# A change to a kernel

A Trainium2 kernel in raw Bass. Each change is traced through the code before it is run; then its result is given, and at the end why.

## The inputs

From the reference program:

~~~python
D_MODEL = 1024
BATCH = 1
SEQ = 256
DEPTH = 2
EPS = 1e-6
ROPE_THETA = 10000.0
D_FF = 2816
CONV_K = 4
BLOCK = 128
D_MIX = 2 * D_MODEL
SSD_WIDTH = D_MIX // 2
SSD_HEAD_DIM = 64
SSD_HEADS = SSD_WIDTH // SSD_HEAD_DIM
SSD_GROUPS = 2
SSD_STATE = 128
SSD_CONV_DIM = SSD_WIDTH + 2 * SSD_GROUPS * SSD_STATE
SSD_CHUNK = 128
ML_WIDTH = D_MIX - SSD_WIDTH
ML_HEADS = 4
ML_V_DIM = ML_WIDTH // ML_HEADS
ML_QK_DIM = ML_V_DIM // 2
ML_CHUNK = 128
HY_SPLITS = (SSD_WIDTH, SSD_CONV_DIM, SSD_HEADS, ML_HEADS * ML_QK_DIM, ML_HEADS * ML_QK_DIM,
             ML_WIDTH, ML_WIDTH, ML_HEADS, ML_HEADS)
HY_IN = sum(HY_SPLITS)
ATT_HEAD_DIM = 64
ATT_HEADS = D_MODEL // ATT_HEAD_DIM
IDX_HEADS = ATT_HEADS // 2
IDX_DIM = ATT_HEAD_DIM
TOPK_MAX = 256
SA_SPLITS = (ATT_HEADS * ATT_HEAD_DIM, ATT_HEAD_DIM, ATT_HEAD_DIM, IDX_HEADS * IDX_DIM, IDX_DIM, IDX_HEADS)
SA_IN = sum(SA_SPLITS)
N_EVEN = (DEPTH + 1) // 2
N_ODD = DEPTH // 2
GRID_W = 64
NA_HEADS = 8
NA_HEAD_DIM = 64
def setup_inputs(seed=0):
    out = dict(first_inputs(seed))
    for name, value in second_inputs(seed + 1).items():
        if name != "x":
            out[name + "_2"] = value
    return out
def setup_inputs(seed=0):
    import zlib
    import numpy as np
    out = dict(_drawn_inputs(seed))
    spreads = {}
    factors = {'hy_conv_b': 2.89,
     'hy_d_skip': 3.611,
     'hy_igate_bias': 64.0,
     'hy_mlstm_norm': 3.438,
     'sa_q_norm': 8.0,
     'sa_k_norm': 8.0,
     'na_q_norm_2': 8.0,
     'na_k_norm_2': 8.0,
     'na_rpb_2': 5.971,
     'gla_gf_up_2': 2.669,
     'gla_gf_bias_2': 22.546,
     'gla_gb_bias_2': 43.04,
     'gla_out_norm_2': 3.886,
     'mla_cq_norm_2': 8.0,
     'mla_ckv_norm_2': 8.0,
     'mla_q_norm_2': 8.0,
     'mla_k_norm_2': 8.0,
     'ffn2_norm_2': 2.696,
     'gla_gb_up_2': 8.0}
    for name, (base, spread) in spreads.items():
        noise = np.random.default_rng([zlib.crc32(name.encode()), seed]).standard_normal(out[name].shape)
        drawn = base * np.exp(spread * noise) if base else spread * noise
        out[name] = __import__('jax').numpy.asarray(drawn.astype(out[name].dtype))
    for name, factor in factors.items():
        out[name] = (out[name] * factor).astype(out[name].dtype)
    return out
~~~

## The kernel

This version passes the check below. Parts that the changes do not touch are left out, as marked.

~~~python
from contextlib import ExitStack
import concourse.bass as bass
import numpy as np
from concourse import mybir
F32 = mybir.dt.float32
F32R = mybir.dt.float32r
BF16 = mybir.dt.bfloat16
I32 = mybir.dt.int32
ALU = mybir.AluOpType
ACT = mybir.ActivationFunctionType
AX = mybir.AxisListType
P = 128
S = 256
TT = S // P
D = 1024
KD = D // P
# ... lines 17 to 21 left out
SLOTS = 4
LEAD = 3
SLOT = 2048
LOOP = 12
COLS = 256
CHUNKS = FF // COLS
SSD_W = 1024
SSD_H = 16
SSD_G = 2
# ... lines 31 to 34 left out
ML_H = 4
# ... lines 36 to 54 left out
GRID_W, WIN_R, WIN_C = 64, 8, 16
ROWS = S // GRID_W
NA_H = 8
RPB_R, RPB_C = 2 * WIN_R - 1, 2 * WIN_C - 1
GLA_H, GLA_DK, GLA_DV, GLA_C = 4, 64, 128, 64
MLA_H, MLA_NOPE, MLA_R, MLA_DV = 4, 128, 64, 128
MLA_QK = MLA_NOPE + MLA_R
Z_NQ, Z_NK, Z_NV = 0, 512, 1024
Z_GQ, Z_GK, Z_GV, Z_GR, Z_GL = 1536, 1792, 2048, 2560, 3072
Z_CQ, Z_CKV, Z_KR, Z_GT = 3104, 3360, 3616, 3680
Z_IN = Z_GT
Z_TILES = (12, 13, 14, 0, 1, 2, 3, 10, 11, 4, 5, 6, 7, 8, 9)
Z_W = [min(COLS, Z_IN - i * COLS) for i in Z_TILES]
G_FFN, G_MIX, G_FFN1, G_MIX2, G_FFN2 = 0, 32, 48, 64, 80
G_CW, G_CB, G_SSD, G_ML, G_GLA, G_CQ, G_CKV = 96, 144, 156, 164, 172, 174, 178
# ... lines 70 to 72 left out
R_GB, R_MQ, R_MK = 256, 768, 960
N_ROW = 1152
C_ID, C_CAUS_T, C_INV = 0, 128, 256
N_EARLY = 288
C_CAUS, C_WIN, C_LE, C_GT, C_GE, C_LT = 288, 800, 864, 992, 1120, 1248
# ... lines 78 to 98 left out
    for at, m in ((C_LE, i <= j), (C_GT, i > j), (C_GE, i >= j), (C_LT, i < j)):
        c[:, at:at + P] = same & m
    half = MLA_R // 2
# ... lines 102 to 110 left out
        self.at = {}
    def __call__(self, sem, n=1):
        self.at[sem.name] = self.at.get(sem.name, 0) + n
# ... lines 114 to 116 left out
        self.next, self.uses, self.filled = 0, [0] * 4, [0] * 4
    def take(self, by_piece=False):
        b = self.next
        self.next = (b + 1) % 4
        self.uses[b] += 1
        self.filled[b] += not by_piece
        return b
# ... lines 124 to 126 left out
        self.see, self.banks, self.piece = Tally(), Banks(), 0
    def link(self, ins):
        ins.then_inc(self.step, 1)
        self.e.wait_ge(self.step, self.see(self.step))
# ... lines 131 to 133 left out
def two_blocks(nc, A, out):
    with ExitStack() as ctx:
# ... lines 136 to 140 left out
        hT = sb("hT", [P, 2, KD, S], F32R)
# ... lines 142 to 152 left out
            cst = sb("cst", [P, ML_H, ML_VA], where=m)
        with ExitStack() as m:
# ... lines 155 to 161 stand in the diff
        heads_in = sb("heads_in", [SSD_H, 2])
        gate_bias = sb("gate_bias", [GATES, 1])
        zeros = sb("zeros", [P, P], BF16)
        ones = sb("ones", [SSD_H, P])
# ... lines 166 to 168 left out
        squares = sb("squares", [P, 2048])
        sums = silu_gate[:, 0, 0:S]
        one_col = sb("one_col", [P, 1])
        root_col = sb("root_col", [P, TT])
# ... lines 173 to 175 left out
        up_parts = squares[:, 1024:2048].rearrange("p (f s) -> p f s", s=S)
        stat = sb("stat", [P, 4, 32])
# ... lines 178 to 183 stand in the diff
        with ExitStack() as m:
            later_const = sb("later_const", [P, N_CONST - N_EARLY], where=m)
            rows = sb("rows", [P, N_ROW], where=m)
            gate_up = sb("gate_up", [16, 2, 256], where=m)
        ctx.enter_context(nc.sbuf_tensor("later_room", [P, TT * SSD_W + ML_H * S], F32))
# ... lines 189 to 217 left out
        with ExitStack() as m:
            soft = sb("soft", [P, 3, TT, S], where=m)
            soft_pT = sb("soft_pT", [P, 2, 512], where=m)
            soft_m = sb("soft_m", [P, 2, 2, TT], where=m)
# ... lines 222 to 240 left out
            mix = sb("mix", [P, TT, D], where=m)
            gt = sb("gt", [P, TT, D], where=m)
# ... lines 243 to 253 left out
            brT = gated[:, :, :, :].rearrange("p q a (k s) -> p q (a k) s", s=S)
# ... lines 255 to 258 left out
            k_turned = gt[:, 0, 768:896].rearrange("p (a c) -> p a c", a=TT)
            k_squares = mix[:, 0, :]
# ... lines 261 to 275 stand in the diff
        full = [sem(f"bank_full{i}") for i in range(4)]
        taken = [sem(f"bank_taken{i}") for i in range(4)]
        piece_done = sem("piece_done")
# ... lines 279 to 283 left out
        na_score, na_biased, na_max, na_exp, na_norm = (
            sem("na_score_full"), sem("na_biased"), sem("na_max_ready"), sem("na_exp_ready"), sem("na_norm_ready"))
        na_flip, na_flipped, na_value, na_hi, na_lo = (
            sem("na_flip_full"), sem("na_flipped"), sem("na_value_full"), sem("na_out_hi"), sem("na_out_lo"))
        na_src, mla_src, c_squares, c_roots = sem("na_src"), sem("mla_src"), sem("c_squares"), sem("c_roots")
        gl_in, gl_log, gl_decays = sem("gl_in"), sem("gl_log"), sem("gl_decays")
        gla_ke, gla_qk, gla_state, go_ready, gr_ready = (
            sem("gla_ke"), sem("gla_qk"), sem("gla_state"), sem("go_ready"), sem("gr_ready"))
        gt_free, mla_max, mla_norm = sem("gt_free"), sem("mla_max"), sem("mla_norm")
# ... lines 293 to 298 left out
        acc_full, acc_taken = sem("acc_full"), sem("acc_taken")
        x_ready, hT_hi, hT_ready = sem("x_ready"), sem("hT_hi"), sem("hT_ready")
        x_squares, sums_ready, sums_full = sem("x_squares"), sem("sums_ready"), sem("sums_full")
        root_col_ready, root_row_full, root_row_ready = sem("root_col_ready"), sem("root_row_full"), sem("root_row_ready")
        gate_scaled, gate_out, up_out = sem("gate_scaled"), sem("gate_out"), sem("up_out")
        mix_ready = sem("mix_ready")
# ... lines 305 to 312 left out
        norm_src, squares_ready = sem("norm_src"), sem("squares_ready")
# ... lines 314 to 319 left out
        ident = const[:, C_ID:C_ID + P]
# ... lines 321 to 325 left out
        def bank_of(b):
            return bank[:, b, :]
        def halves(b, w=COLS):
            return bank[:, b, :].rearrange("p (a c) -> p a c", a=2)[:, :, 0:w]
        def acc2():
            return acc[:, :, :].rearrange("p (a b) c -> p a (b c)", a=TT)
# ... lines 332 to 339 left out
        def claim(t, by_piece=False):
            b = t.banks.take(by_piece)
            if t.banks.uses[b] > 1:
                t.e.wait_ge(taken[b], t.banks.uses[b] - 1)
            return b
        def filled(t):
            b = t.banks.take()
            t.e.wait_ge(full[b], t.banks.filled[b])
            return b
        def load(t, src, i=None):
# ... lines 350 to 365 left out
        def split_hi(t, n, i=None):
            if n < len(PIECES):
                size = PIECES[n]
                t.e.wait_ge(raw_in[n % SLOTS], later(16 * (n // SLOTS + 1), i, 16 * LOOP // SLOTS))
                t.e.activation(part_hi[:, n % SLOTS, 0:size], raw[:, n % SLOTS, 0:size], ACT.Copy).then_inc(hi_ready, 1)
        def split_lo(t, n, i=None):
            if n < len(PIECES):
                size = PIECES[n]
                t.e.wait_ge(hi_ready, later(n + 1, i, LOOP))
                t.e.tensor_tensor(part_lo[:, n % SLOTS, 0:size], raw[:, n % SLOTS, 0:size],
                                  part_hi[:, n % SLOTS, 0:size].bitcast(F32), ALU.subtract).then_inc(lo_ready, 1)
        def next_hi(t):
            t.piece += 1
            split_hi(t, t.piece - 1 + LEAD)
        def next_lo(t):
            t.piece += 1
            split_lo(t, t.piece - 1 + LEAD)
        def through(t):
            return SLOTS + t.piece
        def arrived(t, i=None, n=None):
            if n is None:
                n = t.piece
                t.piece += 1
            t.e.wait_ge(lo_ready, later(n + 1, i, LOOP))
            return n % SLOTS
        def slot_cols(s, part, w=COLS):
            return parts[part][:, s, 0:KD * w].rearrange("p (k c) -> p k c", k=KD)
        def slot_rows(s, part, n=D):
            return parts[part][:, s, 0:2 * n].rearrange("p (k c) -> p k c", k=2)
        PASSES = ((0, 0), (0, 1), (1, 0))
# ... lines 396 to 429 left out
        def down_tile(pe, rows_hl, moving, d, first, last):
            for g, w in PASSES:
                mm = pe.matmul(acc[:, d // 2, (d % 2) * S:(d % 2 + 1) * S], rows_hl(w)[:, d * P:(d + 1) * P], moving(g),
                               start=(first and d % 2 == 0 and g + w == 0), stop=(last and g == 1),
                               skip_group_check=True)
            return mm
# ... lines 436 to 539 left out
        def acc_is_free(t):
            t.e.wait_ge(acc_taken, 4 * t.acc_uses)
            t.e.wait_ge(root_row_ready, t.roots)
            t.acc_uses += 1
# ... lines 544 to 618 left out
        def rms_scalar(t, src, n, d):
            act = t.e
            act.wait_ge(norm_src, t.see(norm_src))
            sq = squares[:, 0:n * d]
            if len(src.shape) == 3:
                sq = sq.rearrange("p (n d) -> p n d", n=n)
            else:
                sq = sq.rearrange("p (a n d) -> p a n d", a=TT, d=d)
            act.activation(sq, src, ACT.Square).then_inc(squares_ready, 1)
            t.see(squares_ready)
        def root_vector(t, total, d, last_factor=False):
# ... lines 630 to 646 left out
            if last_factor:
# ... lines 648 to 657 stand in the diff
            y = root_vector(t, stat[:, 0, 0:n], d)
# ... lines 659 to 667 stand in the diff
                yb = y.rearrange("p (a n) -> p a n", a=TT).unsqueeze(3).to_broadcast([P, TT, n // TT, d])
            t.link(dve.tensor_tensor(src, src, yb, ALU.mult))
        def flip_tensor(t, src, n, rows_out=P, order=None):
# ... lines 671 to 698 left out
        def flip_scalar(t, dst, n, scale=None, rows_out=P):
# ... lines 700 to 710 left out
        def flip_vector(t, dst, n, scale=None, rows_out=P):
# ... lines 712 to 715 left out
        def split_flip_scalar(t, dst, n, scale=None):
# ... lines 717 to 724 left out
        def split_flip_vector(t, dst, n, scale=None, signal=True):
# ... lines 726 to 738 left out
        def project_tensor(t, widths, feature_major=False, hT_k=None, root=False):
# ... lines 740 to 762 left out
        def project_scalar(t, dsts, func=ACT.Copy):
            for dst in dsts:
                b = t.banks.take(by_piece=True)
                next_hi(t)
                t.e.wait_ge(piece_done, through(t))
                for a in range(TT):
                    ins = t.e.activation(dst[:, a, :], halves(b, dst.shape[-1])[:, a, :], func,
                                         scale=root_col[:, a:a + 1])
                ins.then_inc(taken[b], 1)
        def project_vector(t, n):
            for _ in range(n):
                t.banks.take(by_piece=True)
                next_lo(t)
# ... lines 776 to 779 left out
        def project_rows_vector(t, dsts, scale=1.0):
# ... lines 781 to 787 left out
        def down_tensor(t, actT, n, hT_k=None):
            pe = t.e
            acc_is_free(t)
            for k0 in range(0, n, 2):
                s = arrived(t)
                for d in range(KD):
                    for k in (k0, k0 + 1):
                        if hT_k and d == 0:
                            hT_k(k)
                        mm = down_tile(pe, lambda w: slot_rows(s, w)[:, k - k0, :], lambda g: actT[:, g, k, :], d, k == 0,
                                       k == n - 1)
                    if k0 == n - 2 and d in (1, 3, 5):
                        mm.then_inc(acc_full, 1)
                mm.then_inc(piece_done, 1)
# ... lines 802 to 829 left out
        def out_piece(t, actT, k0, first=False, last=False):
# ... lines 831 to 841 left out
            def evicted(b):
                return taken[b], t.banks.uses[b]
# ... lines 844 to 1154 left out
            def evicted(b):
                return taken[b], t.banks.uses[b]
# ... lines 1157 to 1247 left out
            def take():
                b = t.banks.take()
                return evicted(b)
# ... lines 1251 to 1461 left out
        def head_views(ap, at, heads, d=64):
            v = ap[:, :, at:at + heads * d].rearrange("p a (h d) -> p a h d", d=d)
            return v
# ... lines 1465 to 1468 left out
        def flip_scaled_scalar(t, dst, n, scale=1.0):
# ... lines 1470 to 1640 left out
        def evicted(t, b):
            return taken[b], t.banks.uses[b]
        def flip_banks(t, src, n, rows_out=P, order=None):
# ... lines 1644 to 1653 left out
        def gate_scalar(t, n):
            act = t.e
            b = t.banks.take(by_piece=True)
            next_hi(t)
            if n in (4, 8):
                act.wait_ge(gt_free, t.see(gt_free))
            act.wait_ge(piece_done, through(t))
            c = n % 4 * COLS
            for a in range(TT):
                ins = act.activation(gt[:, a, c:c + COLS], halves(b)[:, a, :], ACT.Tanh, scale=root_half[:, a:a + 1])
            ins.then_inc(taken[b], 1)
        def branch_tensor(t, k0):
            pe = t.e
            if k0 == 0:
                acc_is_free(t)
            s = arrived(t)
            for a in range(TT):
                for k in (k0, k0 + 1):
                    for g, w in PASSES:
                        for n in range(2):
                            mm = pe.matmul(acc[:, 2 * a + n, :], brT[:, g, k, a * P:(a + 1) * P],
                                           slot_rows(s, w)[:, k - k0, n * 512:(n + 1) * 512],
                                           start=(k == 0 and g + w == 0), stop=(k == 3 and g == 1))
# ... lines 1677 to 1682 stand in the diff
                if a == 0:
# ... lines 1684 to 1733 stand in the diff
                            mm = pe.matmul(bank[:, b, j * S + a * P:j * S + (a + 1) * P], gg[:, d, a, j * P:(j + 1) * P],
                                           late(incl, P), start=True, stop=True)
                    mm.then_inc(full[b], 1)
                    b = claim(t)
                    for a in range(TT):
# ... lines 1739 to 1748 stand in the diff
                        pe.wait_ge(na_biased, base + i - 1)
# ... lines 1750 to 1755 left out
                if 0 <= h < NA_H:
# ... lines 1757 to 1762 stand in the diff
                            mm = pe.transpose(acc[:, 2, o:o + P], soft[:, h % 3, a, st * P:(st + 1) * P], reverse)
                    mm.then_inc(na_flip, 1)
                h = i - 3
                if h >= 0:
                    pe.wait_ge(na_flipped, base + h + 1)
                    if h > 1:
                        pe.wait_ge(na_lo, base + h - 1)
                    r = lo(h)
                    for st in range(TT):
                        mm = pe.matmul(acc[r:r + 64, 3, 0:S], z[:, st, Z_NV + h * 64:Z_NV + (h + 1) * 64],
# ... lines 1773 to 1802 stand in the diff
                        .then_inc(taken[b], 1)
# ... lines 1804 to 1818 stand in the diff
                    act.wait_ge(na_flip, base + h + 1)
                    act.activation(soft_pT[:, h % 2, :], acc[:, 2, :], ACT.Copy).then_inc(na_flipped, 1)
                h = i - 3
                if h >= 0:
# ... lines 1823 to 1858 stand in the diff
                    dve.scalar_tensor_tensor(s, acc[:, i % 2, :].rearrange("p (a c) -> p a c", a=TT), 0.125,
# ... lines 1860 to 1865 stand in the diff
                    t.link(dve.reciprocal(soft_r[:, h % 2, :], soft_m[:, h % 2, 1, :]))
                    for a in range(TT):
                        ins = dve.tensor_scalar(soft[:, h % 3, a, :], soft[:, h % 3, a, :],
# ... lines 1869 to 1880 stand in the diff
            for b in range(4):
                dve.wait_ge(*evicted(t, b))
# ... lines 1883 to 1945 left out
        def gla_scalar(t, l):
# ... lines 1947 to 1953 left out
            for parity in range(2):
                b = filled(t)
                act.activation(go[:, :, parity::2, :].rearrange("p a j v -> p j a v"),
                               bank_of(b).rearrange("p (j a v) -> p j a v", j=2, a=TT), ACT.Copy).then_inc(taken[b], 1)
            act.wait_ge(*evicted(t, b))
# ... lines 1959 to 1963 left out
        def gla_vector(t, l):
# ... lines 1965 to 1971 stand in the diff
                    dve.wait_ge(full[of_half[j]], filled_to[2 * d + j])
# ... lines 1973 to 1985 left out
                dve.wait_ge(*evicted(t, of_half[c % 2]))
                dve.sem_inc(taken[of_half[1 - c % 2]], 1)
            masks = late(C_LE, 2 * P).rearrange("p (d n) -> p d n", d=2)
            for h in range(GLA_H):
                b = filled(t)
                dve.tensor_tensor(am[:, :, :, :], bank_of(b).rearrange("p (d a n) -> p d a n", d=2, a=TT),
                                  masks.unsqueeze(2).to_broadcast([P, 2, TT, P]), ALU.mult).then_inc(taken[b], 1)
# ... lines 1993 to 1999 stand in the diff
                dve.wait_ge(*b)
            y = mean_root_vector(t, TT * GLA_H, P, lambda: project_vector(t, 1))
            dve.wait_ge(gr_ready, t.see(gr_ready))
# ... lines 2003 to 2011 left out
        def mla_tensor(t, l, go_made):
# ... lines 2013 to 2020 left out
            for i in range(MLA_H + 3):
# ... lines 2022 to 2042 left out
                if h >= 0:
# ... lines 2044 to 2048 left out
                    mm.then_inc(full[b], 1)
                    values.append(evicted(t, b))
# ... lines 2051 to 2057 stand in the diff
                if i in (0, 1):
                    next_hi(t)
                if 2 <= i <= 5:
                    gate_scalar(t, 6 + i)
            for i in range(MLA_H + 3):
                if i < MLA_H:
                    b = filled(t)
                    act.wait_ge(mla_max, MLA_H * l + i + 1)
                    for a in range(TT):
                        ins = act.activation(soft[:, i % 3, a, :], bank[:, b, a * S:(a + 1) * S], ACT.Exp,
                                             bias=soft_m[:, i % 2, 0, a:a + 1], accum_out=soft_m[:, i % 2, 1, a:a + 1],
                                             scale=mla_scale[:, a * MLA_H + i:a * MLA_H + i + 1])
# ... lines 2070 to 2072 left out
                if 0 <= h < MLA_H:
                    b = filled(t)
                    act.activation(soft_pT[:, h % 2, :], bank_of(b), ACT.Copy).then_inc(taken[b], 1)
                h = i - 3
# ... lines 2077 to 2083 stand in the diff
            exps = []
            def fill(i):
# ... lines 2086 to 2091 left out
            for i in range(MLA_H + 3):
# ... lines 2093 to 2110 left out
                if h >= 0:
                    b = filled(t)
                    dve.wait_ge(flip_hi, t.see(flip_hi))
# ... lines 2114 to 2121 stand in the diff
            all_taken(t)
# ... lines 2123 to 2129 stand in the diff
                for c in range(n):
                    b = claim(t, by_piece=(c == n - 1))
                    for a in range(TT):
                        for k in range(2):
                            for p, q in PASSES:
                                mm = pe.matmul(bank[:, b, a * 256:(a + 1) * 256], brT[:, p, 2 * i + k, a * P:(a + 1) * P],
# ... lines 2136 to 2168 stand in the diff
                project_scalar(t, [z[:, :, i * COLS:i * COLS + w] for i, w in zip(Z_TILES[lo:hi], Z_W[lo:hi])])
            def written(n=1):
                act.wait_ge(*evicted(t, (t.banks.next - n) % 4))
# ... lines 2172 to 2176 left out
            for i in range(2):
                for a in range(TT):
                    o = 2 * i + a
                    ins = act.activation(squares[:, o * 256:(o + 1) * 256], z[:, a, Z_CQ + i * 256:Z_CQ + (i + 1) * 256],
                                         ACT.Square, accum_out=stat[:, 0, 24 + o:25 + o])
# ... lines 2182 to 2187 stand in the diff
            for i, n in enumerate((3, 4)):
                for c in range(n):
                    if c == n - 1:
                        b = t.banks.take(by_piece=True)
                        next_hi(t)
                        act.wait_ge(piece_done, through(t))
# ... lines 2194 to 2204 left out
            act.wait_ge(norm_src, t.see(norm_src))
            act.activation(squares[:, 0:TT * MLA_H * MLA_QK], lq[:, :, :].rearrange("p a c -> p (a c)"), ACT.Square)
            act.activation(k_squares, lk[:, :, :, :].rearrange("p a h d -> p (a h d)"), ACT.Square)
            for a in range(TT):
                ins = act.activation(kr[:, a, 0:64], z[:, a, Z_KR:Z_KR + 64], ACT.Square,
                                     accum_out=stat[:, 0, 28 + a:29 + a])
# ... lines 2211 to 2233 stand in the diff
        def c_gain(l, k):
            at = (G_CQ if k < 2 else G_CKV) + 2 * l + k % 2
            return gain[:, at:at + 1]
        def triple_vector(t, l):
# ... lines 2238 to 2244 left out
            root_vector(t, stat[:, 0, 24:28], 256)
# ... lines 2246 to 2257 stand in the diff
            for at, table in zip((R_MQ, R_MK), tables):
# ... lines 2259 to 2299 left out
            dve.tensor_tensor(kr[:, :, :].rearrange("p a (h d) -> p a h d", h=MLA_H),
# ... lines 2301 to 2324 stand in the diff
                                         ALU.mult, ALU.subtract).then_inc(taken[b], 1)
# ... lines 2326 to 2358 left out
        at = 0
# ... lines 2360 to 2364 left out
        at = 0
# ... lines 2366 to 2564 left out
~~~

## The check

Each version is built for the chip and then run in the instruction-level simulator with its race detector on. The run must end, and the outputs must be finite and agree with the reference within bounds. A version can fail by a data race, a semaphore race, a deadlock, NaN or inf, wrong values, a read of memory that it has not written, or a refusal by the build. The simulator fills memory that was never written with NaN and refuses most reads of bytes that still belong to an earlier tile.

## Change 1, to the kernel above

~~~diff
--- before.py
+++ after.py
@@ -155,7 +155,7 @@
             gain_rows = sb("gain_rows", [P, 2, P], where=m)
             rope_t = sb("rope_t", [P, 3, TT * 32], where=m)
             w_gates = sb("w_gates", [P, KD, GATES], where=m)
-        ctx.enter_context(nc.sbuf_tensor("gated_room", [P, 2048], F32))
+        gated_room = ctx.enter_context(nc.sbuf_tensor("gated_room", [P, 2048], F32))
         const = sb("const", [P, N_EARLY])
         gain = sb("gain", [P, N_GA + N_GB])
         d_skip = sb("d_skip", [P, SSD_H])
@@ -178,6 +178,8 @@
         x_tok = squares[:, :].rearrange("p (a d) -> p a d", a=TT)
         gdec = sb("gdec", [P, 2, 2, 4])
         heads4 = sb("heads4", [ML_H, 1])
+        acc = ctx.enter_context(nc.psum_tensor("acc", [P, 4, 512], F32))
+        bank = ctx.enter_context(nc.psum_tensor("bank", [P, 4, 512], F32))
         with ExitStack() as m:
             xs = sb("xs", [P, TT, SSD_W], where=m)
             mk = sb("mk", [P, ML_H, S], where=m)
@@ -261,15 +263,14 @@
             na_qT = mix[:, 1, :].rearrange("p (k s) -> p k s", s=S)
             na_kT = silu_gate[:, :, :].rearrange("p a (k s) -> p (a k) s", s=S)
             gg = z[:, :, 0:512].rearrange("p a (d n) -> p d a n", d=2)
-            ge = z[:, :, 512:1024].rearrange("p a (d n) -> p d a n", d=2)
+            ge = gated_room[:, 1024:2048].rearrange("p (d a n) -> p d a n", d=2, a=TT)
+            g_raw = acc[:, 2:4, :].rearrange("p d (a n) -> p d a n", a=TT)
             ke = mix[:, 0, :].rearrange("p (d a n) -> p d a n", d=2, a=TT)
             gst = soft[:, :, :, :].rearrange("p n a s -> p (n a s)").rearrange("p (d j n v) -> p d j n v", d=2, j=2, n=3)
             am = squares[:, 0:512].rearrange("p (d a n) -> p d a n", d=2, a=TT)
-            glT = squares[0:16, 512:1024].rearrange("p (d s) -> p d s", d=2)
+            glT = mix[0:16, 1, 0:512].rearrange("p (d s) -> p d s", d=2)
             gqT, gkT = (squares[:, n:n + 512].rearrange("p (j s) -> p j s", j=2) for n in (1024, 1536))
             a_in = squares[:, 1024:2048].rearrange("p (h a n) -> p h a n", h=GLA_H, a=TT)
-        acc = ctx.enter_context(nc.psum_tensor("acc", [P, 4, 512], F32))
-        bank = ctx.enter_context(nc.psum_tensor("bank", [P, 4, 512], F32))
         raw_in = [sem(f"raw_in{i}") for i in range(SLOTS)]
         hi_ready, lo_ready = sem("hi_ready"), sem("lo_ready")
         flip_hi = sem("flip_hi")
@@ -648,10 +649,13 @@
                 return y, w
             t.link(dve.tensor_tensor(y, y, w, ALU.mult))
             return y
-        def mean_root_vector(t, n, d, behind_sum=None):
+        def squares_wanted(t):
+            t.e.sem_inc(norm_src, 1)
+            t.see(norm_src)
+        def mean_root_vector(t, n, d, behind_sum=None, wanted=False):
             dve = t.e
-            dve.sem_inc(norm_src, 1)
-            t.see(norm_src)
+            if not wanted:
+                squares_wanted(t)
             dve.wait_ge(squares_ready, t.see(squares_ready))
             t.link(dve.tensor_reduce(stat[:, 0, 0:n], squares[:, 0:n * d].rearrange("p (n d) -> p n d", n=n), AX.X,
                                      ALU.add))
@@ -659,9 +663,9 @@
             if behind_sum:
                 behind_sum()
             return y
-        def rms_vector(t, src, n, d, behind_sum=None):
+        def rms_vector(t, src, n, d, behind_sum=None, wanted=False):
             dve = t.e
-            y = mean_root_vector(t, n, d, behind_sum)
+            y = mean_root_vector(t, n, d, behind_sum, wanted)
             if len(src.shape) == 3:
                 yb = y.unsqueeze(2).to_broadcast([P, n, d])
             else:
@@ -1677,6 +1681,21 @@
                 if k0 and a == 0:
                     mm.then_inc(acc_full, 1)
             mm.then_inc(piece_done, 1)
+        def branch_halves_tensor(t, k0):
+            pe = t.e
+            if k0 == 0:
+                acc_is_free(t)
+            s = arrived(t)
+            for n in range(2):
+                for a in range(TT):
+                    for k in (k0, k0 + 1):
+                        for g, w in PASSES:
+                            mm = pe.matmul(acc[:, 2 * n + a, :], brT[:, g, k, a * P:(a + 1) * P],
+                                           slot_rows(s, w)[:, k - k0, n * 512:(n + 1) * 512],
+                                           start=(k == 0 and g + w == 0), stop=(k == 3 and g == 1))
+                if k0 and n == 0:
+                    mm.then_inc(acc_full, 1)
+            mm.then_inc(piece_done, 1)
         def combine(t, n):
             dve = t.e
             for a in range(TT):
@@ -1684,50 +1703,40 @@
                     dve.wait_ge(acc_full, t.see(acc_full))
                 else:
                     dve.wait_ge(piece_done, through(t))
-                for h in range(2 if n == 2 and a else 1):
-                    w = D // 2 if n == 2 and a else D
-                    c = slice(h * w, (h + 1) * w)
-                    dst = gt if n else mix
-                    t.link(dve.scalar_tensor_tensor(dst[:, a, c], gt[:, a, c], 1.0, acc2()[:, a, c], ALU.add, ALU.mult))
-                    if n:
-                        ins = dve.tensor_tensor(mix[:, a, c], mix[:, a, c], gt[:, a, c], ALU.add)
-                        if n == 2 and a:
-                            ins.then_inc(mix_ready, 1)
-                        else:
-                            t.link(ins)
+                dst = gt if n else mix
+                t.link(dve.scalar_tensor_tensor(dst[:, a, :], gt[:, a, :], 1.0, acc2()[:, a, :], ALU.add, ALU.mult))
+                if n:
+                    t.link(dve.tensor_tensor(mix[:, a, :], mix[:, a, :], gt[:, a, :], ALU.add))
             dve.sem_inc(acc_taken, 4)
             t.see(acc_taken, 4)
-            if n < 2:
-                dve.sem_inc(gt_free, 1)
+            dve.sem_inc(gt_free, 1)
+        def combine_half(t, n):
+            dve = t.e
+            if n == 0:
+                dve.wait_ge(acc_full, t.see(acc_full))
+            else:
+                dve.wait_ge(piece_done, through(t))
+            c = slice(n * 512, (n + 1) * 512)
+            for a in range(TT):
+                t.link(dve.scalar_tensor_tensor(gt[:, a, c], gt[:, a, c], 1.0, acc[:, 2 * n + a, :], ALU.add, ALU.mult))
+                ins = dve.tensor_tensor(mix[:, a, c], mix[:, a, c], gt[:, a, c], ALU.add)
+                if a:
+                    ins.then_inc(mix_ready, 1)
+                else:
+                    t.link(ins)
+            dve.sem_inc(acc_taken, 2)
+            t.see(acc_taken, 2)
         def na_tensor(t, l):
             pe = t.e
             base = NA_H * l
             lo = lambda h: 64 * (h % 2)
             state = {}
             def fill(i):
-                if i == 1:
-                    b = claim(t)
-                    for d in range(2):
-                        for a in range(TT):
-                            mm = pe.transpose(bank[0:16, b, d * S + a * P:d * S + (a + 1) * P],
-                                              z[:, a, Z_GL + 16 * d:Z_GL + 16 * d + 16], ident)
-                    mm.then_inc(full[b], 1)
-                    state["low"] = evicted(t, b)
-                if i == 2:
-                    pe.wait_ge(*state["low"])
-                    for d in range(2):
-                        b = claim(t)
-                        for a in range(TT):
-                            mm = pe.matmul(bank[:, b, a * 256:(a + 1) * 256], glT[:, d, a * P:(a + 1) * P],
-                                           gate_up[:, d, :], start=True, stop=True)
-                        mm.then_inc(full[b], 1)
                 if i == 4:
                     flip_banks(t, lambda k, a: z[:, a, Z_GQ + k * P:Z_GQ + (k + 1) * P], 2)
                     flip_banks(t, lambda k, a: z[:, a, Z_GK + k * P:Z_GK + (k + 1) * P], 2)
-                if i in (7, 8):
-                    d, incl, rest = ((0, C_LE, C_GT), (1, C_GE, C_LT))[i - 7]
-                    if d == 0:
-                        pe.wait_ge(gl_decays, t.see(gl_decays))
+                if i in (8, 9):
+                    d, incl, rest = ((0, C_LE, C_GT), (1, C_GE, C_LT))[i - 8]
                     b = claim(t)
                     for j in range(2):
                         for a in range(TT):
@@ -1739,10 +1748,8 @@
                         mm = pe.matmul(bank[:, b, a * 256:(a + 1) * 256], late(rest, P), gg[:, d, a, :],
                                        start=True, stop=True)
                     mm.then_inc(full[b], 1)
-                if i in NA_GATES:
+                if i in NA_PIECES:
                     project_tensor(t, [COLS])
-            pe.wait_ge(acc_taken, 4 * t.acc_uses)
-            pe.wait_ge(root_row_ready, t.roots)
             for i in range(NA_H + 3):
                 if i < NA_H:
                     if i > 1:
@@ -1757,6 +1764,8 @@
                     pe.wait_ge(na_norm, base + h + 1)
                     if h:
                         pe.wait_ge(na_flipped, base + h)
+                    else:
+                        pe.wait_ge(gl_decays, t.see(gl_decays))
                     for st in range(TT):
                         for a in range(TT):
                             o = st * S + a * P
@@ -1773,30 +1782,22 @@
                                        soft_pT[:, h % 2, st * S:(st + 1) * S], start=(st == 0), stop=(st == TT - 1),
                                        skip_group_check=True)
                     mm.then_inc(na_value, 1)
+            project_tensor(t, [COLS])
             pe.wait_ge(na_lo, base + NA_H)
             branch_tensor(t, 0)
-        NA_GATES = (1, 3, 5, 9)
+        NA_PIECES = (1, 3, 5, 7)
         def na_scalar(t, l):
             act = t.e
             base = NA_H * l
             tau = 1.0 / 16.0
             def fill(i):
-                if i == 1:
-                    b = filled(t)
-                    act.activation(glT[:, :, :], bank[0:16, b, :].rearrange("p (d s) -> p d s", d=2), ACT.Copy)\
-                        .then_inc(taken[b], 1)
-                if i == 2:
-                    t.banks.take(), t.banks.take()
                 if i == 4:
                     b = filled(t)
                     act.activation(gqT[:, :, :], bank_of(b).rearrange("p (j s) -> p j s", j=2), ACT.Copy,
                                    scale=float(GLA_DK) ** -0.5).then_inc(taken[b], 1)
                     t.banks.take()
-                    act.wait_ge(gl_in, t.see(gl_in))
-                    t.link(act.activation(ge[:, :, :, :], ge[:, :, :, :], ACT.Exp))
-                    act.activation(ge[:, :, :, :], ge[:, :, :, :], ACT.Ln, bias=1.0).then_inc(gl_log, 1)
-                if i in (7, 8):
-                    d = i - 7
+                if i in (8, 9):
+                    d = i - 8
                     b = filled(t)
                     act.activation(ep[:, d, :, :], bank_of(b).rearrange("p (j s) -> p j s", j=2), ACT.Exp, scale=tau)
                     act.activation(em[:, d, :, :], bank_of(b).rearrange("p (j s) -> p j s", j=2), ACT.Exp, scale=-tau)\
@@ -1804,15 +1805,20 @@
                     b = filled(t)
                     act.activation(ke[:, d, :, :], bank_of(b).rearrange("p (a n) -> p a n", a=TT), ACT.Exp, scale=tau)\
                         .then_inc(taken[b], 1)
-                if i in NA_GATES:
-                    gate_scalar(t, NA_GATES.index(i))
+                if i == 1:
+                    project_scalar(t, [z[:, :, Z_TILES[14] * COLS:Z_TILES[14] * COLS + Z_W[14]]])
+                elif i in NA_PIECES:
+                    gate_scalar(t, NA_PIECES.index(i) - 1)
+            def exponential(i):
+                act.wait_ge(na_max, base + i + 1)
+                for a in range(TT):
+                    ins = act.activation(soft[:, i % 3, a, :], soft[:, i % 3, a, :], ACT.Exp,
+                                         bias=soft_m[:, i % 2, 0, a:a + 1], accum_out=soft_m[:, i % 2, 1, a:a + 1])
+                ins.then_inc(na_exp, 1)
             for i in range(NA_H + 3):
-                if i < NA_H:
-                    act.wait_ge(na_max, base + i + 1)
-                    for a in range(TT):
-                        ins = act.activation(soft[:, i % 3, a, :], soft[:, i % 3, a, :], ACT.Exp,
-                                             bias=soft_m[:, i % 2, 0, a:a + 1], accum_out=soft_m[:, i % 2, 1, a:a + 1])
-                    ins.then_inc(na_exp, 1)
+                early = i == 0 or i in NA_PIECES
+                if early:
+                    exponential(i)
                 fill(i)
                 h = i - 2
                 if 0 <= h < NA_H:
@@ -1823,36 +1829,23 @@
                     act.wait_ge(na_value, base + h + 1)
                     r = 64 * (h % 2)
                     act.activation(brT[r:r + 64, 0, h // 2, :], acc[r:r + 64, 3, 0:S], ACT.Copy).then_inc(na_hi, 1)
+                if i < NA_H and not early:
+                    exponential(i)
+            gate_scalar(t, 3)
             next_hi(t)
         def na_vector(t, l):
             dve = t.e
             base = NA_H * l
-            g3, e3 = z[:, :, 0:512], z[:, :, 512:1024]
             def fill(i):
-                if i == 1:
-                    t.banks.take()
-                if i == 2:
-                    for d in range(2):
-                        b = filled(t)
-                        bias = rows[:, R_GB + d * 256:R_GB + (d + 1) * 256]
-                        dve.tensor_tensor(gg[:, d, :, :], bank_of(b).rearrange("p (a n) -> p a n", a=TT),
-                                          bias.unsqueeze(1).to_broadcast([P, TT, 256]), ALU.add).then_inc(taken[b], 1)
-                        dve.wait_ge(taken[b], t.banks.uses[b])
-                    dve.scalar_tensor_tensor(e3, g3, -1.0, g3, ALU.mult, ALU.min).then_inc(gl_in, 1)
                 if i == 4:
                     t.banks.take()
                     b = filled(t)
                     dve.tensor_copy(gkT[:, :, :], bank_of(b).rearrange("p (j s) -> p j s", j=2)).then_inc(taken[b], 1)
-                if i == 5:
-                    dve.wait_ge(gl_log, t.see(gl_log))
-                    dve.scalar_tensor_tensor(g3, g3, 0.0, e3, ALU.min, ALU.subtract).then_inc(gl_decays, 1)
-                if i in (7, 8):
+                if i in (8, 9):
                     t.banks.take(), t.banks.take()
-                if i in NA_GATES:
+                if i in NA_PIECES:
                     project_vector(t, 1)
-                if i == 9:
-                    grow(t)
-            for i in range(NA_H + 3):
+            for i in range(NA_H + 4):
                 if i < NA_H:
                     dve.wait_ge(na_score, base + i + 1)
                     s = soft[:, i % 3, :, :]
@@ -1860,6 +1853,12 @@
                                              na_bias[:, i, :, :], ALU.mult, ALU.add).then_inc(na_biased, 1)
                     dve.wait_ge(na_biased, base + i + 1)
                     dve.tensor_reduce(soft_m[:, i % 2, 0, :], s, AX.X, ALU.max, negate=True).then_inc(na_max, 1)
+                h = i - 4
+                if h >= 0:
+                    dve.wait_ge(na_hi, base + h + 1)
+                    r = 64 * (h % 2)
+                    dve.tensor_tensor(brT[r:r + 64, 1, h // 2, :], acc[r:r + 64, 3, 0:S],
+                                      brT[r:r + 64, 0, h // 2, :].bitcast(F32), ALU.subtract).then_inc(na_lo, 1)
                 h = i - 1
                 if 0 <= h < NA_H:
                     dve.wait_ge(na_exp, base + h + 1)
@@ -1869,12 +1868,8 @@
                                                 soft_r[:, h % 2, a:a + 1], None, ALU.mult)
                     ins.then_inc(na_norm, 1)
                 fill(i)
-                h = i - 3
-                if h >= 0:
-                    dve.wait_ge(na_hi, base + h + 1)
-                    r = 64 * (h % 2)
-                    dve.tensor_tensor(brT[r:r + 64, 1, h // 2, :], acc[r:r + 64, 3, 0:S],
-                                      brT[r:r + 64, 0, h // 2, :].bitcast(F32), ALU.subtract).then_inc(na_lo, 1)
+            grow(t)
+            project_vector(t, 1)
             next_lo(t)
         def grow(t):
             dve = t.e
@@ -1965,7 +1960,6 @@
             dve = t.e
             updates = [t.banks.take() for _ in range(4)]
             filled_to = [t.banks.filled[b] for b in updates]
-            next_lo(t)
             for d in range(2):
                 of_half = updates[2 * d:2 * d + 2]
                 for j in range(2):
@@ -1993,7 +1987,9 @@
                 dve.wait_ge(*evicted(t, b))
                 t.link(dve.tensor_tensor(a_in[:, h, :, :], am[:, 0, :, :], am[:, 1, :, :], ALU.add))
             dve.sem_inc(gla_state, 1)
+            t.piece += 1
             combine(t, 0)
+            split_lo(t, t.piece - 1 + LEAD)
             project_vector(t, 1)
             outs = [evicted(t, t.banks.take()) for _ in range(2)]
             for b in outs:
@@ -2051,7 +2047,7 @@
             for k0 in (0, 2):
                 pe.wait_ge(*values[k0])
                 pe.wait_ge(*values[k0 + 1])
-                branch_tensor(t, k0)
+                branch_halves_tensor(t, k0)
         def mla_scalar(t, l):
             act = t.e
             def fill(i):
@@ -2077,7 +2073,6 @@
                 if h >= 0:
                     b = filled(t)
                     act.activation(brT[:, 0, h, :], bank[:, b, 0:S], ACT.Copy).then_inc(flip_hi, 1)
-            next_hi(t)
             next_hi(t)
         def mla_vector(t, l):
             dve = t.e
@@ -2114,8 +2109,6 @@
                     dve.tensor_tensor(brT[:, 1, h, :], bank[:, b, 0:S], brT[:, 0, h, :].bitcast(F32), ALU.subtract)\
                         .then_inc(taken[b], 1)
             next_lo(t)
-            next_lo(t)
-            combine(t, 2)
         def triple_tensor(t, l):
             pe = t.e
             pe.wait_ge(later_in, later_loaded(l))
@@ -2123,7 +2116,24 @@
             project_tensor(t, Z_W[0:5], hT_k=hT_waits(t), root=True)
             pe.wait_ge(*evicted(t, (t.banks.next - 3) % 4))
             c_made = flip_banks(t, lambda k, a: z[:, a, Z_CQ + k * P:Z_CQ + (k + 1) * P], 4)
+            b = claim(t)
+            for d in range(2):
+                for a in range(TT):
+                    mm = pe.transpose(bank[0:16, b, d * S + a * P:d * S + (a + 1) * P],
+                                      z[:, a, Z_GL + 16 * d:Z_GL + 16 * d + 16], ident)
+            mm.then_inc(full[b], 1)
+            low_made = evicted(t, b)
             project_tensor(t, Z_W[5:6])
+            pe.wait_ge(*low_made)
+            pe.wait_ge(acc_taken, 4 * t.acc_uses)
+            pe.wait_ge(root_row_ready, t.roots)
+            for d in range(2):
+                for a in range(TT):
+                    pe.matmul(acc[:, 2 + d, a * 256:(a + 1) * 256], glT[:, d, a * P:(a + 1) * P], gate_up[:, d, :],
+                              start=True, stop=False)
+                    mm = pe.matmul(acc[:, 2 + d, a * 256:(a + 1) * 256], ones[0:1, :],
+                                   rows[0:1, R_GB + d * 256:R_GB + (d + 1) * 256], start=False, stop=True)
+            mm.then_inc(gl_in, 1)
             for i, n in enumerate((3, 4)):
                 s = arrived(t)
                 pe.wait_ge(*c_made[i])
@@ -2136,33 +2146,52 @@
                                                slot_rows(s, q, n * 256)[:, k, c * 256:(c + 1) * 256],
                                                start=(k == 0 and p + q == 0), stop=(k == 1 and p == 1))
                     mm.then_inc(piece_done if c == n - 1 else full[b], 1)
-            project_tensor(t, Z_W[6:10])
+            project_tensor(t, Z_W[6:11])
             pe.wait_ge(mla_src, t.see(mla_src))
             flip_banks(t, lambda h, a: lq[:, a, h * MLA_QK:h * MLA_QK + P], 4)
             flip_banks(t, lambda h, a: lk[:, a, h, :], 4)
             flip_banks(t, lambda k, a: qr[:, a, k * P:(k + 1) * P], 2)
             flip_banks(t, lambda k, a: kr[:, a, k * P:(k + 1) * P], 2)
-            project_tensor(t, Z_W[10:12])
+            project_tensor(t, Z_W[11:13])
             pe.wait_ge(na_src, t.see(na_src))
             flip_banks(t, lambda k, a: z[:, a, Z_NQ + k * P:Z_NQ + (k + 1) * P], 4, order=reverse)
             n_made = flip_banks(t, lambda k, a: z[:, a, Z_NK + k * P:Z_NK + (k + 1) * P], 4)
-            project_tensor(t, Z_W[12:15])
+            project_tensor(t, Z_W[13:14])
             for b in n_made:
                 pe.wait_ge(*b)
             na_tensor(t, l)
             mla_tensor(t, l, gla_tensor(t, l))
             banks = []
+            def flip_mix(half):
+                pe.wait_ge(mix_ready, t.see(mix_ready))
+                for k0 in (4 * half, 4 * half + 2):
+                    b = claim(t)
+                    for k in (k0, k0 + 1):
+                        for a in range(TT):
+                            mm = pe.transpose(bank[:, b, (k - k0) * S + a * P:(k - k0) * S + (a + 1) * P],
+                                              mix[:, a, k * P:(k + 1) * P], ident)
+                    mm.then_inc(full[b], 1)
+                    banks.append(evicted(t, b))
+            flip_mix(0)
             for k0 in range(0, KD, 2):
-                if k0 % 4 == 0:
-                    pe.wait_ge(mix_ready, t.see(mix_ready))
-                b = claim(t)
-                for k in (k0, k0 + 1):
-                    for a in range(TT):
-                        mm = pe.transpose(bank[:, b, (k - k0) * S + a * P:(k - k0) * S + (a + 1) * P],
-                                          mix[:, a, k * P:(k + 1) * P], ident)
-                mm.then_inc(full[b], 1)
-                banks.append(evicted(t, b))
-            down_tensor(t, hT, KD, lambda k: pe.wait_ge(*banks[k // 2]))
+                s = arrived(t)
+                for d in range(KD):
+                    if k0 == 0 and d == 0:
+                        pe.wait_ge(acc_taken, 4 * t.acc_uses - 2)
+                        pe.wait_ge(root_row_ready, t.roots)
+                    if k0 == 0 and d == 4:
+                        pe.wait_ge(acc_taken, 4 * t.acc_uses)
+                        t.acc_uses += 1
+                    for k in (k0, k0 + 1):
+                        if d == 0:
+                            pe.wait_ge(*banks[k // 2])
+                        mm = down_tile(pe, lambda w: slot_rows(s, w)[:, k - k0, :], lambda g: hT[:, g, k, :], d, k == 0,
+                                       k == KD - 1)
+                    if k0 == KD - 2 and d in (1, 3, 5):
+                        mm.then_inc(acc_full, 1)
+                mm.then_inc(piece_done, 1)
+                if k0 == 0:
+                    flip_mix(1)
         def triple_scalar(t, l):
             act = t.e
             def project(lo, hi):
@@ -2182,6 +2211,9 @@
             ins.then_inc(c_squares, 1)
             project(3, 5)
             split_flip_scalar(t, brT, 4, lambda k: c_gain(l, k))
+            b = filled(t)
+            act.activation(glT[:, :, :], bank[0:16, b, :].rearrange("p (d s) -> p d s", d=2), ACT.Copy)\
+                .then_inc(taken[b], 1)
             project(5, 6)
             rms_scalar(t, head_views(z, Z_NQ, NA_H, 64), TT * NA_H, 64)
             act.wait_ge(c_roots, t.see(c_roots))
@@ -2211,23 +2243,35 @@
             ins.then_inc(squares_ready, 1)
             t.see(squares_ready)
             project(7, 8)
-            rms_scalar(t, head_views(z, Z_NK, NA_H, 64), TT * NA_H, 64)
-            project(8, 9)
-            written()
-            act.activation(z[:, :, Z_GR:Z_GR + 512], z[:, :, Z_GR:Z_GR + 512], ACT.Silu).then_inc(gr_ready, 1)
-            project(9, 10)
+            act.wait_ge(gl_in, t.see(gl_in))
+            t.link(act.activation(ge[:, :, :, :], g_raw, ACT.Abs))
+            t.link(act.activation(ge[:, :, :, :], ge[:, :, :, :], ACT.Exp, scale=-1.0))
+            act.activation(ge[:, :, :, :], ge[:, :, :, :], ACT.Ln, bias=1.0).then_inc(gl_log, 1)
+            project(8, 10)
+            b = t.banks.take(by_piece=True)
+            t.piece += 1
+            act.wait_ge(piece_done, through(t))
+            for a in range(TT):
+                o = Z_TILES[10] * COLS
+                ins = act.activation(z[:, a, o:o + COLS], halves(b)[:, a, :], ACT.Copy, scale=root_col[:, a:a + 1])
+            ins.then_inc(taken[b], 1)
             flip_out(t, lqT, 4, gain[:, G_MQ + l:G_MQ + l + 1], P, 0)
             flip_out(t, lkT, 4, gain[:, G_MK + l:G_MK + l + 1], P, 0)
             flip_out(t, lqrT, 2, None, P, 0)
             t.banks.take()
-            project(10, 12)
+            rms_scalar(t, head_views(z, Z_NK, NA_H, 64), TT * NA_H, 64)
+            split_hi(t, t.piece - 1 + LEAD)
+            act.activation(z[:, :, Z_GR:Z_GR + 512], z[:, :, Z_GR:Z_GR + 512], ACT.Silu).then_inc(gr_ready, 1)
+            project(11, 13)
             flip_out(t, na_qT, 4, gain[:, G_NQ + l:G_NQ + l + 1], P, 0)
             flip_out(t, na_kT, 4, gain[:, G_NK + l:G_NK + l + 1], P, 0)
-            project(12, 15)
+            project(13, 14)
             na_scalar(t, l)
             gla_scalar(t, l)
             mla_scalar(t, l)
             for k0 in range(0, KD, 2):
+                if k0 == 4:
+                    next_hi(t)
                 b = filled(t)
                 act.activation(hT[:, 0, k0:k0 + 2, :], halves(b), ACT.Copy, scale=0.5).then_inc(flip_hi, 1)
             down_scalar(t, KD, to_x=True)
@@ -2246,12 +2290,13 @@
             dve.sem_inc(c_roots, 1)
             project_vector(t, 2)
             split_flip_vector(t, brT, 4, lambda k: c_gain(l, k), signal=False)
+            t.banks.take()
             project_vector(t, 1)
-            def norm_heads(at, banks):
+            def norm_heads(at, banks, wanted=False):
                 for b in banks:
                     dve.wait_ge(*b)
                 v = head_views(z, at, NA_H, 64)
-                rms_vector(t, v, TT * NA_H, 64)
+                rms_vector(t, v, TT * NA_H, 64, wanted=wanted)
             tables = [gt[:, n, 512:768].rearrange("p (n a c) -> p n a c", n=4, a=TT) for n in range(2)]
             cos = late(C_COS, 64).rearrange("p (a c) -> p a c", a=TT)
             sin = late(C_SIN, 64).rearrange("p (a c) -> p a c", a=TT)
@@ -2301,24 +2346,37 @@
                               k_turned.unsqueeze(2).to_broadcast([P, TT, MLA_H, 64]),
                               ky.to_broadcast([P, TT, MLA_H, 64]), ALU.mult).then_inc(mla_src, 1)
             dve.wait_ge(mla_src, t.see(mla_src))
-            norm_heads(Z_NK, [k_made])
-            dve.sem_inc(na_src, 1)
+            squares_wanted(t)
             project_vector(t, 2)
+            t.banks.take(by_piece=True)
             flip_out(t, lqT, 4, gain[:, G_MQ + l:G_MQ + l + 1], P, 1)
             flip_out(t, lkT, 4, gain[:, G_MK + l:G_MK + l + 1], P, 1)
             t.banks.take()
             b = filled(t)
             dve.tensor_copy(lkrT[:, :, :], halves(b)).then_inc(taken[b], 1)
+            norm_heads(Z_NK, [k_made], wanted=True)
+            dve.sem_inc(na_src, 1)
+            next_lo(t)
             project_vector(t, 2)
             flip_out(t, na_qT, 4, gain[:, G_NQ + l:G_NQ + l + 1], P, 1)
             flip_out(t, na_kT, 4, gain[:, G_NK + l:G_NK + l + 1], P, 1)
-            project_vector(t, 3)
+            dve.wait_ge(gl_log, t.see(gl_log))
+            for d in range(2):
+                ins = dve.scalar_tensor_tensor(gg[:, d, :, :], g_raw[:, d, :, :], 0.0, ge[:, d, :, :], ALU.min,
+                                               ALU.subtract)
+            ins.then_inc(gl_decays, 1)
+            project_vector(t, 1)
             t.see(root_row_ready)
             dve.wait_ge(bias_ready, l + 1)
             na_vector(t, l)
             gla_vector(t, l)
             mla_vector(t, l)
+            t.piece += 1
+            combine_half(t, 0)
             for k0 in range(0, KD, 2):
+                if k0 == 4:
+                    combine_half(t, 1)
+                    split_lo(t, t.piece - 1 + LEAD)
                 b = filled(t)
                 dve.wait_ge(flip_hi, t.see(flip_hi))
                 dve.scalar_tensor_tensor(hT[:, 1, k0:k0 + 2, :], halves(b), 0.5, hT[:, 0, k0:k0 + 2, :].bitcast(F32),
~~~

### Trace

1. Hunks in order.
- `gated_room` gets a name, and `acc`/`bank` are allocated earlier.
- `ge` moves to `gated_room[:, 1024:2048]`, `g_raw` is acc banks 2 and 3, and `glT` moves to `mix[0:16, 1, 0:512]`.
- `squares_wanted` splits the `norm_src` increment off.
- `branch_halves_tensor` and `combine_half` serve the third branch (`acc_full`, `acc_taken`, `mix_ready`).
- `na_*` loses the low-rank gate work. Its pieces sit at i = 1, 3, 5, 7 plus one after the loop, its decay sums at 8 and 9, and the DVE lo copy one trip later.
- `gla_vector` and `mla_*` shift one split each.
- `triple_*` gains the gate transposes and bias matmul, regroups the pieces, delays the NK norm, and interleaves the mix flips with the down product.

2. Pieces. PE now takes z pieces 0-4, 5, two c pieces, 6-10, 11-12, 13, then z14 at i=1, gates 0-2 at i=3, 5, 7, and gate 3: 15+4, as before. Scalar runs `project(8, 10)`, a manual piece 10, `project(11, 13)`, `project(13, 14)`, z14, and gates `index(i) - 1` = 0, 1, 2, then 3. DVE runs 2, a bare take, `next_lo`, 2, 1, then four in `fill` and one after. All agree. Does the delayed split of piece 10 starve PE? It makes z13 (LEAD 3). PE needs only z11 and z12 before `na_src`, and those were split at pieces 8 and 9. No cycle.

3. Banks. The GL transpose bank follows two c flip banks: PE `claim`, scalar `filled`, DVE `t.banks.take()`, all with filled+1. In `na_*` the order is z14, g0, Q, K, g1, g2, A8, B8, A9, B9, g3 on all three engines. A8 reuses Q's bank, B8 K's, A9 g1's, B9 g2's, and g3 A8's; each is evicted earlier in its reader's order.

4. GL source and `glT`. GL is columns 3072-3103, in z piece 0; the PE wait on `(next - 3) % 4` after five pieces covers piece 2 and therefore piece 0. `glT` is written by scalar, and PE waits `low_made`. The next visible writer of mix row 1 is `na_qT`, behind full banks that PE fills after the gate matmuls. The omitted aliases of `mix` cannot be checked.

5. Bias matmul. In bank 2+d, a=0 runs start then stop, then a=1 starts. The Trainium skill's PSUM page says first_mm clears bits and not data, so the finished a=0 half survives. Operands are K=16 `glT` x `gate_up`, then K=1 `ones` x `rows[0:1]`, fp32 in SBUF to PSUM; each half is 256 columns. `rows` should be covered by `later_in`, which PE waits on first; the loader is left out. PE also waits `acc_taken` 4*uses and `root_row_ready` beforehand; the latter's producer is not shown, though the projections already need the root column.

6. `g_raw` lifetime. Scalar waits `gl_in`, runs Abs, Exp(-x), Ln(1+x) with links, then increments `gl_log`. DVE computes min(g,0) - ln(1+exp(-|g|)), the same formula as before. Could PE overwrite bank 2 or 3 meanwhile? Scores use banks 0 and 1. The first bank-2 write, at h=0, now has `pe.wait_ge(gl_decays, ...)`, and bank 3 comes later still. This also covers the removed wait at i=7. No collision.

7. `ge` and `gg` storage. If `gated` starts the room, `ge` covers `brT[:, 1]`. Its c-product readers finish before scalar's waited piece. The next writer is DVE's lo copy, after DVE itself read `ge` and PE's chain through `gl_decays`. `gg` overwrites NQ columns 0-511. DVE has by then waited for an NK flip bank, filled after all NQ transposes, and the skill says matmuls complete in program order.

8. NK norm. `squares_wanted` fires before `k_made` is waited on. Does scalar then square NK that its own eviction may not have landed? NK is z pieces 5 and 6. Piece 10 reuses piece 6's bank, so PE's claim waited for that `taken`, and scalar waited for piece 10's `piece_done`. The landing is ordered. The removed `written()` before Silu raises the same question for pieces 7 and 8. The flip banks after piece 10 reuse their banks, and scalar waits on the third of those or later ones. DVE still waits `k_made` before its own multiply. The `norm_src` and `squares_ready` order stays NQ, mla, NK.

9. Attention trips. At i=0 and 1, exp comes early. At i=2 scalar waits flip 0 (needs exp 0, norm 0), then does exp 2. DVE at i=2 needs only exp 1. At i=4 DVE does lo(0) before waiting exp 3, which was early. At i=5 DVE does lo(1) and waits exp 4, placed after scalar's flip 2 and value 1; PE value 1 requires no lo, flip 2 requires norm 2 from DVE trip 3. At i=7 DVE waits exp 6 at scalar's trip-6 end: value 3 needs lo(1), finished on DVE trip 5. Last: value 7 on PE trip 10 needs lo(5), DVE trip 9; lo(7) falls on DVE trip 11, hence range `NA_H + 4`. No cycle. `soft[:, i % 3]` at i=3 is rewritten after score 3, behind the PE transposes of h=0. `soft_m` slots are released by `na_exp` waited one trip earlier.

10. `grow` now follows the loop, before g3's take. Its waits over four banks are then exactly A8, B8, A9, B9, which cover `ep`, `em` and `ke`. Scalar evicts these without needing DVE's `grow`.

11. Third branch. Halves put (n, a) in bank 2n+a, and `combine_half` reads the same bank for columns n*512. `acc_full` rises once after banks 0 and 1 finish; half 1 waits `piece_done` with `t.piece` already raised. `acc_taken` rises 2+2. With U uses, PE waits 4U-2 for d=0 (banks 0, 1) and 4U at d=4 (bank 2). DVE reaches `combine_half(1)` after the two flip banks of half 0, which PE filled before the down product. `mix_ready` gets one per half, two waits.

12. Splits at the end. B0 makes D1, B1 makes D2, D0 makes D3. Scalar and DVE do B1's at k0=4, with B0's slot finished because the first flip banks followed it. PE needs D2 only after `flip_mix(1)`. `banks[k // 2]` is filled before each use: entries 0 and 1 first, 2 and 3 before k0=4. `gla_vector` moves B1's split behind `combine(0)`; its two successor pieces are already split.

13. No visible fault remains. The riskiest access is scalar's Square of NK after the early `norm_src`, closed by piece 10's bank reuse; next is `g_raw`, closed by the `gl_decays` wait at h=0. Left-out aliases of `mix` and `gated` keep some doubt. The forecast is a pass.

Verdict before the run: it passes the check (chance of passing: 77 in 100).

### Result

The version passed the check. It also gave the right result on a Trainium2 chip.

## Why change 1 passed

A near version deadlocked:

~~~text
DeadlockException: Deadlock detected!
simulate(): machine quiescent with 55 timeline(s) still parked — deadlock:
  core 0 I-15698: parked on SemWait { wait: SyncWait { sync_type: semaphore, id: 111, ant_name: Some("bank_taken0"), wait_mode: sem_ge_imm, wait_value: Some(30), wait_reg: None }, receive_overhead_ns: 29 }
  core 0 I-1
~~~

From that version to this one:

~~~diff
--- before.py
+++ after.py
@@ -2349,5 +2349,5 @@
             squares_wanted(t)
             project_vector(t, 2)
-            t.banks.take()
+            t.banks.take(by_piece=True)
             flip_out(t, lqT, 4, gain[:, G_MQ + l:G_MQ + l + 1], P, 1)
             flip_out(t, lkT, 4, gain[:, G_MK + l:G_MK + l + 1], P, 1)
~~~

The delicate place is z piece 10, which DVE no longer counts through `project_vector`. Its split is delayed, so the bank and the split are counted apart: `t.banks.take(by_piece=True)`, later `next_lo(t)`. The rule is in the code. `take` adds `not by_piece` to `filled[b]`, and `filled(t)` waits for `full[b]` to reach that tally. `project_scalar` and `project_vector` both take such a piece with `by_piece=True` and scalar waits on `piece_done`, so the piece adds nothing to the `full` tally. Scalar's hand-written piece 10 uses the same flag.

The near version differs only in that flag. Its DVE tally for that bank is one too high from then on. Six flip banks follow piece 10 and the fourth, the second of `lkT`, returns to the same bank. If DVE drains it, as `flip_out(t, lkT, 4, ..., P, 1)` suggests, it asks for a `full` count one above what PE has posted. DVE stops, its evictions stop, and PE cannot claim banks.

The message shows an instruction parked on `bank_taken0` at 30. That fits a claim waiting for a missing eviction, likely on PE; the excerpt names neither the engine nor DVE's own wait, and the bodies of `flip_out` and `flip_banks`, on which the count of six banks rests, are left out.

The trace in hindsight. The forecast was right, but the deciding flag was passed over. Step 2 is false where it says DVE runs "a bare take": the line is `t.banks.take(by_piece=True)`, and the bare take is the near version that deadlocked. Its "All agree" compared piece order and never the `filled` tally. Step 3 checked such a tally only for the GL transpose bank, where a plain `take()` is correct.

The waits in steps 6, 9 and 11 recount correctly. The pass settles for this build the doubts about aliases of `mix` and `gated` in steps 4, 7 and 13 and about the `rows` loader in step 5; those rested on left-out lines. Step 8's claim about which flip banks scalar waits for also rested on the left-out `flip_out`.

To carry over. When a change replaces a counting helper with a hand-written bank take so that part of its work can be delayed, check on each engine that the take advances the same tallies as the helper, including whether the bank is announced by `full` or by `piece_done`.
